# A change to a kernel

A Trainium2 kernel in raw Bass. Each change is traced through the code before it is run; then its result is given, and at the end why.

## The inputs

From the reference program:

~~~python
D_MODEL = 1024
BATCH = 1
SEQ = 256
DEPTH = 2
GRID_W = 64
CTX_LEN = 256
N_MIXERS = 2
N_MAMBA = (DEPTH + 1) // 2
N_HYENA = DEPTH // 2
DEEPNORM_ALPHA = (2 * DEPTH) ** 0.25
DEEPNORM_BETA = (8 * DEPTH) ** -0.25
LN_EPS = 1e-5
RMS_EPS = 1e-5
SSM_INNER = 2 * D_MODEL
SSM_HEAD_DIM = 64
SSM_HEADS = SSM_INNER // SSM_HEAD_DIM
SSM_GROUPS = 4
SSM_STATE = 128
SSM_CHUNK = 128
SSM_CONV = 3
SSM_CONV_DIM = SSM_INNER + 2 * SSM_GROUPS * SSM_STATE
SSM_IN_DIM = SSM_INNER + SSM_CONV_DIM + 2 * SSM_HEADS
HYENA_ORDER = 2
HYENA_SHORT = 3
HYENA_EMB = 33
HYENA_FF = 64
HYENA_INNER_MLPS = 2
HYENA_STEEP_DECAY = 0.3
HYENA_GENTLE_DECAY = 1.5
HYENA_TARGET = 1e-2
HYENA_NORM_EPS = 1e-6
PEER_HEADS = 8
PEER_NKEYS = 128
PEER_EXPERTS = PEER_NKEYS * PEER_NKEYS
PEER_DK = 256
PEER_TOPK = 16
PEER_BLOCK = 128
kernel_name = 'hybrid_ssd_hyena_peer_dit'
~~~

The reference program's inputs, by name, type and shape:

~~~text
x: float32 [1, 256, 1024]
c: float32 [1, 1024]
ctx: float32 [1, 256, 1024]
c_ctx: float32 [1024]
ada_w: float32 [2, 1024, 6144]
ada_b: float32 [2, 6144]
ln_g: float32 [2, 2, 1024]
ln_b: float32 [2, 2, 1024]
m_w_in: float32 [1, 1024, 5184]
m_conv_w: float32 [1, 3, 3, 3072]
m_conv_b: float32 [1, 3072]
m_a_log: float32 [1, 2, 32]
m_dt_bias: float32 [1, 2, 32]
m_d: float32 [1, 32]
m_norm_w: float32 [1, 2048]
m_w_out: float32 [1, 2048, 1024]
h_w_in: float32 [1, 1024, 3072]
h_conv_w: float32 [1, 3, 3072]
h_conv_b: float32 [1, 3072]
h_f_w1: float32 [1, 33, 64]
h_f_b1: float32 [1, 64]
h_f_w2: float32 [1, 2, 64, 64]
h_f_b2: float32 [1, 2, 64]
h_f_w3: float32 [1, 64, 4096]
h_freq: float32 [1, 64]
h_bias: float32 [1, 2, 1024]
h_w_out: float32 [1, 1024, 1024]
p_wq: float32 [2, 1024, 2048]
p_k1: float32 [2, 8, 128, 128]
p_k2: float32 [2, 8, 128, 128]
p_u: float32 [2, 16384, 1024]
p_v: float32 [2, 16384, 1024]
~~~

## The kernel

This version passes the check below. Parts that the changes do not touch are left out, as marked.

~~~python
import math
from contextlib import ExitStack
import concourse.bass as bass
from concourse import mybir
F32 = mybir.dt.float32
F32R = mybir.dt.float32r
U32 = mybir.dt.uint32
ACT = mybir.ActivationFunctionType
ALU = mybir.AluOpType
AX = mybir.AxisListType
P = 128
D = 1024
KD = D // P
T = 256
TT = T // P
GRID_W = 64
ROWS = T // GRID_W
DEPTH = 2
ALPHA = (2 * DEPTH) ** 0.25
EPS = 1e-5
INNER = 2 * D
HEADS = 32
HD = 64
GROUPS = 4
HPG = HEADS // GROUPS
GW = HPG * HD
XBC_CT = (INNER + 2 * GROUPS * P) // P
CTX_CT = XBC_CT - GROUPS
GATES = (2, 5)
PARTS = 6
ADA_FIRST = (KD - 2, 0)
ADA_TILES = PARTS * KD
FRONT_ROWS = 5
Z_DOTS = (4, 2, 4, 2, 4, 2, 4, 2)
CONV_TILES = (16, 17, 18, 19, 0, 1, 2, 3, 4, 5, 6, 7, 20, 21, 8, 9, 10, 11, 12, 13, 14, 15, 22, 23)
CONV_WITH_CTX = tuple(q for q, ct in enumerate(CONV_TILES) if ct < CTX_CT)
OUT_LATE = INNER // P - 4
CONV_DOTS = (1, 1, 2, 3, 4, 5, 6, 7)
WEIGH_FIRST = (16, 18, 20, 23)
ORDER = 2
HY_EPS = 1e-6
HY_FF = 64
HY_EMB = 33
PH = 8
NK = 128
TOPK = 16
HALVED = 5
NROW = 2 * PH
BLK = 256
RING = 4
HYENA_RING = 5
# ... lines 52 to 58 stand in the diff
UVR = 8
DIAG = 8
LOWEST = -3.0e38
V_CW, V_CB, V_NW = 0, 216, 240
V_HCW, V_HCB, V_HB, V_C, V_AB = 256, 328, 352, 368, 384
V_LAG = V_AB + DEPTH * ADA_TILES
V_LNG = V_LAG + TT
V_LNB = V_LNG + 2 * DEPTH * KD
V_COLS = V_LNB + 2 * DEPTH * KD
C_ID, C_LE, C_GE, C_LT, C_GT, C_ONE, C_IOTA = range(7)
H_FWD, H_INV, H_COLS = 0, 4 * P, 8 * P
FC_WS, FC_WD, FC_W1, FC_COLS = 1536, 1664, 1792, 1920
PIECES = 2 * ORDER
SPECTRA = ((0, 256, 0), (P, 256, 0), (1024, P, 1), (512 + P, 256, 1), (1280, P, 0))
(DC_F0, DC_F1, DC_F2, DC_B1, DC_B0, DC_B3, DC_IF2, DC_IF3, DC_IB2, DC_IB3, DC_TF2, DC_TB3) = range(12)
class BankPlan:
    def __init__(self):
        self.count = [0] * 8
        self.where = {}
    def use(self, key, bank):
        assert key not in self.where, key
        self.where[key] = (bank, self.count[bank], 0)
        self.count[bank] += 1
    def loop(self, rounds, uses):
        per = [sum(b == bank for _, b in uses) for bank in range(8)]
        seen = [0] * 8
        for key, bank in uses:
            assert key not in self.where, key
            self.where[key] = (bank, self.count[bank] + seen[bank], per[bank])
            seen[bank] += 1
        for bank in range(8):
            self.count[bank] += rounds * per[bank]
    def __call__(self, key, i=0):
        bank, base, per = self.where[key]
        return bank, base + i * per if per else base
class Ring:
    def __init__(self, buffers, loaded):
        self.buffers, self.loaded = buffers, loaded
        self.blocks, self.done = [], []
    def add(self, block, done):
        self.blocks.append(block)
        self.done.append(done)
        return self, len(self.blocks) - 1
    def slot(self, n):
        return n % len(self.buffers), 16 * (n // len(self.buffers) + 1)
class Chain:
    def __init__(self, sem):
        self.sem, self.n = sem, 0
    def __call__(self, instruction):
        instruction.then_inc(self.sem, 1)
        self.n += 1
        return self.n
def build_program(nc, A, out):
    ctx = ExitStack()
    with ctx:
        build_in(nc, A, out, ctx)
def build_in(nc, A, out, ctx):
    sems = {}
    def sem(name):
        if name not in sems:
            sems[name] = ctx.enter_context(nc.semaphore(name))
        return sems[name]
    def sb(scope, name, shape, dt=F32):
        return scope.enter_context(nc.sbuf_tensor(name, shape, dt))
    cst = sb(ctx, "constants", [P, 7, P])
    vec = sb(ctx, "channel_vectors", [P, V_COLS])
    xres = sb(ctx, "x_residual", [P, TT, D])
    wring = [sb(ctx, f"weight_block{s}", [P, 2048]) for s in range(RING)]
    lnb = sb(ctx, "ln_gain_bias", [P, 2, D])
    gate = [sb(ctx, f"gate{j}", [P, D]) for j in range(2)]
    s_col = sb(ctx, "silu_c_columns", [P, KD, 2])
    silu_and_products = sb(ctx, "silu_c_row_and_products", [P, 2 * D])
    s_row, dotj = (silu_and_products[:, j * D:(j + 1) * D] for j in range(2))
    ada = [sb(ctx, f"modulation_columns{l}", [P, PARTS, KD]) for l in range(DEPTH)]
    ada_c = sb(ctx, "context_modulation_columns", [P, 2, KD])
    lnt = sb(ctx, "layer_norm_tmp", [P, 2, 512])
    small = sb(ctx, "layer_norm_small", [P, TT, 24])
    folded = sb(ctx, "folded_bias", [P, KD])
    banks = ctx.enter_context(nc.psum_tensor("bank", [P, 8, 512], F32))
    ps = [banks[:, b, :] for b in range(8)]
# ... lines 139 to 328 left out
    for t in range(TT):
        for j in range(2):
            plan.use(("hhT", t, j), 4 * t + j)
    def plan_vtok(o, h):
        for j in (2 * h, 2 * h + 1):
            plan.use(("vtok", o, j), j % 2)
    def plan_vs(o, h):
        for n in (2 * h, 2 * h + 1):
            plan.use(("vs", o, n, 0), 2 + 2 * (n % 2))
            plan.use(("vs", o, n, 1), 3 + 2 * (n % 2))
    def plan_inv(o, h):
        for c in (2 * h, 2 * h + 1):
            plan.use(("inv", o, c), c % 2)
    for i, b in enumerate(HYENA_BLOCKS):
        plan.use(("hu", b), 6 + i % 2)
        if i in (4, 6, 9, 10):
            plan_vtok(*((0, 0), (0, 1), (1, 0), (1, 1))[(4, 6, 9, 10).index(i)])
        if i in (5, 6, 10, 11):
            plan_vs(*((0, 0), (0, 1), (1, 0), (1, 1))[(5, 6, 10, 11).index(i)])
        if i in (7, 8):
            plan_inv(0, i - 7)
        if i == 8:
            for h in range(2):
                plan.use(("gate", 1, 0, h), 2 + h)
    plan_inv(1, 0)
    plan_inv(1, 1)
    for h in range(2):
        plan.use(("gate", 1, 1, h), 4 + h)
    for j in range(4):
        plan.use(("hout", j), (6, 7, 0, 1)[j])
    plan_peer(1)
    weight_ring = Ring(wring, [sem(f"weight_block{s}_loaded") for s in range(RING)])
    query_rings = [Ring([w], [sem(f"query_block{b}_loaded")]) for b, w in ((4, late_scores), (5, fc), (6, silu_and_products))]
    hyena_ring = Ring(hring, [sem(f"hyena_weight_block{s}_loaded") for s in range(HYENA_RING)])
    def columns(name, b):
        return A[name][b].rearrange("p (k c) -> p k c", k=KD)
    def rows(name, b):
        return A[name][b].rearrange("p (k c) -> p k c", k=2)
    place = {}
    w_used = sem("weight_blocks_used")
    used = [0]
    def by_count():
        used[0] += 1
        return w_used, used[0]
    def by_bank(key):
        b, n = plan(key)
        return full[b], n + 1
    def stage(name, b0, aps, done, ring=weight_ring):
        for n, ap in enumerate(aps):
            place[name, b0 + n] = ring.add(ap, done(b0 + n))
    def split_done(name, n):
        return sem("weights_lo"), SPLIT[name] + 2 * (n + 1)
    ada_dots = [4 * FRONT_ROWS]
    def stage_ada(l, b0, b1, ring=weight_ring):
        for b in range(b0, b1):
            ada_dots[0] += 2
            place[f"ada{l}_rows", b] = ring.add(rows(f"ada_rows{l}", b), (sem("modulation_rows_used"), ada_dots[0]))
    stage("ada0", 0, [columns("ada_shift", b) for b in range(3)], lambda n: by_bank("ada0") if n == 2 else by_count())
    for n in range(XBC_CT // 2):
        stage("xbc", n, [columns("m_in_blocks", INNER // BLK + CONV_TILES[2 * n] // 2)], lambda n: split_done("xbc", n))
        if 1 <= n < 5:
            stage_ada(1, n - 1, n)
    stage_ada(0, 5, 9)
    staged = 9
    for b in range(8):
        stage("z", b, [columns("m_in_blocks", b)], lambda n: by_bank(("z", n)))
        upto = 9 + sum(Z_DOTS[:b + 1]) // 2
        stage_ada(0, staged, upto)
        staged = upto
    for b in range(8):
        stage("mout", b, [rows("m_out_blocks", b)], lambda n: split_done("mout", n))
        if b >= 4:
            stage_ada(1, b, b + 1)
    def stage_queries(l):
        for b in range(8):
            if (l, b) == (0, HALVED):
                continue
            ring = query_rings[b - 4] if b == 4 or l and 4 < b < 7 else weight_ring
            stage(("wq", l), b, [columns(f"wq_blocks{l}", b)], lambda n: by_bank((f"q{n}", l, 1) if n <= 1 else ("q", l, n)), ring)
    stage_queries(0)
# ... lines 409 to 417 stand in the diff
    phase = sem("phase_ended")
    def phase_end(eng, n):
        eng.drain().then_inc(phase, 1)
        eng.wait_ge(phase, 5 * n)
    def wait_read(eng, key, i=0):
        b, n = plan(key, i)
        eng.wait_ge(read[b], n + 1)
    def wait_full(eng, key, i=0):
        b, n = plan(key, i)
        eng.wait_ge(full[b], n + 1)
        return b
    def unit(l, s_, k):
        n = l * UNITS + s_ * TOPK + k
        return n, n % UVR, 16 * (n // UVR + 1)
    def turns(s_):
        if s_ < PSTEPS - 1:
            return [(k, PAIR) for k in range(0, TOPK, PAIR)]
        return [(k, PAIR) for k in range(0, TOPK - PAIR, PAIR)] + [(k, 1) for k in range(TOPK - PAIR, TOPK)]
    def turn(l, s_, k):
        return unit(l, s_, k)[0] // PAIR + l * (PAIR - 1) + (k % PAIR if s_ == PSTEPS - 1 else 0)
    def half_block(name, q):
        ring, n = place[name, q // 2]
        w = ring.buffers[ring.slot(n)[0]]
        if name == "mout":
            return w[:, (q % 2) * D:(q % 2 + 1) * D].rearrange("p (k c) -> p k c", k=KD)
        return w[:, :].rearrange("p (k c) -> p k c", k=KD)[:, :, (q % 2) * P:(q % 2 + 1) * P]
    def block_in(eng, at):
        ring, n = at
        slot, loaded = ring.slot(n)
        eng.wait_ge(ring.loaded[slot], loaded)
        return ring.buffers[slot]
    def weights_lo(eng, tt, name, hi, lo, q):
        eng.wait_ge(sem("weights_hi"), SPLIT[name] + q + 1)
        j = q % len(hi)
        tt(lo[j][:, :, :], half_block(name, q), hi[j][:, :, :].bitcast(F32), ALU.subtract).then_inc(sem("weights_lo"), 1)
    def conv_tile(q):
        return CONV_TILES[q]
    def conv_tap(q, i, j):
        c = V_CW + (3 * i + j) * 24 + conv_tile(q)
        return vec[:, c:c + 1]
    block = ctx.enter_context(nc.Block())
    @block.sync
    def _(sp):
        sp.dma_start(vec[:], A["channel_vectors"]).then_inc(sem("vectors_in"), 16)
        def weights(n0, n1, ring=weight_ring):
            for n in range(n0, n1):
                if n >= len(ring.buffers):
                    sp.wait_ge(*ring.done[n - len(ring.buffers)])
                slot = ring.slot(n)[0]
                k = ring.blocks[n].shape[1]
                dst = ring.buffers[slot][:, :].rearrange("p (k c) -> p k c", k=k)
                sp.dma_start(dst, ring.blocks[n]).then_inc(ring.loaded[slot], 16)
        def at(*key):
            return place[key][1]
        def ln_rows(l, j):
            sp.wait_ge(sem("norms_applied"), TT * (2 * l + j))
            sp.dma_start(lnb[:, 0, :], A["ln_g"][l, j].partition_broadcast(P)).then_inc(sem("ln_rows_in"), 16)
            sp.dma_start(lnb[:, 1, :], A["ln_b"][l, j].partition_broadcast(P)).then_inc(sem("ln_rows_in"), 16)
        def ln_row(l):
            sp.wait_ge(sem("norms_applied"), TT * (2 * l + 1))
            sp.dma_start(lnb[0:1, 0, :], A["ln_g"][l, 1:2, :]).then_inc(sem("ln_row_in"), 16)
            sp.dma_start(lnb[0:1, 1, :], A["ln_b"][l, 1:2, :]).then_inc(sem("ln_row_in"), 16)
        weights(0, 1)
        sp.dma_start(c_rows[0], A["c"].rearrange("o d -> (o d)").partition_broadcast(P)).then_inc(sem("c_rows_in"), 16)
        sp.dma_start(c_rows[1], A["c_ctx"].partition_broadcast(P)).then_inc(sem("c_rows_in"), 16)
        def front(b):
            sp.dma_start(front_rows[b], rows("ada_rows0", b)).then_inc(sem(f"front_rows{b}_in"), 16)
        front(1)
        weights(1, 2)
        front(2)
        weights(2, 3)
        front(3)
        front(4)
        front(0)
        sp.dma_start(wdt, A["dt_weights"].rearrange("p (k c) -> p k c", k=KD)).then_inc(sem("dt_weights_in"), 16)
        sp.dma_start(hT[:, :, :], A["tokens_T"].rearrange("p (k t) -> p k t", k=KD)).then_inc(sem("tokens_in"), 16)
        weights(3, 4)
        sp.dma_start(dtb[:], A["m_dt_bias"].rearrange("o a b -> (a b) o")).then_inc(sem("dt_in"), 16)
        sp.dma_start(cst[:], A["constants"].rearrange("p (a b) -> p a b", a=7)).then_inc(sem("constants_in"), 16)
        sp.dma_start(aneg[:], A["m_a_log"].rearrange("o a b -> (o a b)").partition_broadcast(P)).then_inc(sem("scan_rows_in"), 16)
        sp.dma_start(dskip[:], A["m_d"].rearrange("o b -> (o b)").partition_broadcast(P)).then_inc(sem("scan_rows_in"), 16)
        weights(4, at("ada0_rows", 5))
        sp.wait_ge(sem("mixer_input_lo"), KD)
        for dst, src in [
            (fv[:, 0:1], A["h_f_b1"].rearrange("o f -> f o")), (fv[:, 1:2], A["h_f_b2"][0, 0:1, :].rearrange("o f -> f o")),
            (fv[:, 2:3], A["h_f_b2"][0, 1:2, :].rearrange("o f -> f o")), (fv[:, 3:4], A["h_freq"].rearrange("o f -> f o")),
            (fw1, A["h_f_w1"][0]), (fw2, A["h_f_w2"][0].rearrange("j a b -> a j b")), (feat, A["filter_features"]),
        ]:
            sp.dma_start(dst, src).then_inc(sem("filter_network_in"), 16)
        sp.dma_start(xres[:], A["x"].rearrange("o (t p) d -> p (o t) d", p=P)).then_inc(sem("x_in"), 16)
        weights(at("ada0_rows", 5), at("z", 0))
        sp.wait_ge(sem("x_weighted_first_used"), 2)
        ln_rows(0, 0)
        weights(at("z", 0), at("mout", 1) + 1)
        sp.wait_ge(sem("sine"), 3)
        sp.dma_start(hdram, hid[:, 0, :]).then_inc(sem("hidden_stored"), 16)
        weights(at("mout", 1) + 1, at(("wq", 0), 3) + 1)
        def peer(l):
            sp.dma_start(kT[:, :, :], A["p_keys_T"][l].rearrange("p (r k) -> p r k", r=NROW)).then_inc(sem("keys_in"), 16)
            weights(l, l + 1, query_rings[0])
            if l == 0:
                sp.dma_start(fc[:, 0:FC_COLS], A["filter_constants"]).then_inc(sem("filter_in"), 16)
# ... lines 520 to 527 stand in the diff
                        wait_read(sp, ("mout", 2 * t + h))
                for h in range(2):
                    src = columns("wq_blocks0", HALVED)
                    sp.dma_start(query_half(h), src[:, 4 * h:4 * h + 4, :]).then_inc(sem("query_halves_in"), 16)
            weights(at(("wq", l), 7 if l else HALVED + 1), at(("wq", l), 7) + 1)
            ln_row(l)
        phase_end(sp, 1)
        peer(0)
        def filter_piece(m):
            h, o = divmod(m, 2)
            if m == 0:
                sp.wait_ge(sem("experts_chosen"), PH)
            else:
                wait_full(sp, ("hflt", m - 1, TT - 1, 0))
                wait_full(sp, ("hflt", m - 1, TT - 1, 1))
                sp.wait_ge(sem("lag_decay"), TT * h)
            c = A["h_f_w3"][0][:, o * 2 * D:(o + 1) * 2 * D].rearrange("p (s c) -> p s c", s=2)
            for side in range(2):
                sp.dma_start(w3[:, side, :, :], halves(c[:, side, h * 512:(h + 1) * 512])).then_inc(sem("filter_weights_in"), 16)
            if o == 0:
                sp.dma_start(delta, A["decay_rates"][h * 512:(h + 1) * 512].partition_broadcast(P).rearrange("p (r c) -> p r c", r=2)).then_inc(sem("decay_rates_in"), 16)
        for m in range(PIECES):
            filter_piece(m)
        n, slot, landed = unit(0, PSTEPS - 1, TOPK - 1)
        sp.wait_ge(uv_loaded[slot], landed)
        for j in range(HYENA_RING):
            sp.wait_ge(sem("combined"), n - UVR + 1 + j + 1)
            weights(j, j + 1, hyena_ring)
        phase_end(sp, 2)
        weights(HYENA_RING, 8, hyena_ring)
        sp.dma_start(hc[:], A["hyena_constants"]).then_inc(sem("hyena_in"), 16)
        weights(8, len(hyena_ring.blocks), hyena_ring)
        ln_rows(1, 0)
        sp.wait_ge(sem("spectrum_done"), 8 * ORDER)
        weights(at(("wq", 1), 0), at(("wq", 1), 3) + 1)
        wait_full(sp, ("hout", 1))
        peer(1)
        for t in range(TT):
            for h in range(2):
                sp.wait_ge(sem("out_halves"), 2 * t + h + 1)
                sp.dma_start(out[0, t * P:(t + 1) * P, h * 512:(h + 1) * 512], xres[:, t, h * 512:(h + 1) * 512]).then_inc(sem("out_stored"), 16)
        sp.wait_ge(sem("out_stored"), 64)
    @block.tensor
    def _(pe):
        mm = nc.tensor.matmul
        def begin(key, i=0):
            b, n = plan(key, i)
            pe.wait_ge(read[b], n)
            return b
        def filter_network(j):
            b = begin(("hid", j))
            if j == 0:
                pe.wait_ge(sem("filter_network_in"), 112)
                last = mm(ps[b][0:HY_FF, 0:T], fw1, feat, start=True, stop=True)
            else:
                pe.wait_ge(sem("sine"), j)
                last = mm(ps[b][0:HY_FF, 0:T], fw2[:, j - 1, :], hid[:, 0, :], start=True, stop=True)
            last.then_inc(full[b], 1)
        def gate_rows(l, j):
            pe.wait_ge(sem("gate_diagonals"), 2 * l + j + 1)
            diagonals = gdiag[:, :] if l else diagonal0[j]
            for h in range(2):
                b = begin(("gate", l, j, h))
                mm(ps[b][:, :], cst[:, C_ONE, :], diagonals[:, h * 512:(h + 1) * 512], start=True, stop=True).then_inc(full[b], 1)
        pe.wait_ge(sem("silu_c"), 1)
        b = begin("ada0")
        for n in range(3):
            w = block_in(pe, place["ada0", n])
            for c in range(2):
                o = 2 * (2 * n + c)
                for k in range(KD):
                    last = mm(ps[b][:, o:o + 2], w[:, k * BLK + c * P:k * BLK + (c + 1) * P], s_col[:, k, :],
                              start=(k == 0), stop=(k == KD - 1))
            if n < 2:
                last.then_inc(w_used, 1)
        last.then_inc(full[b], 1)
        def step_rows():
            pe.wait_ge(sem("dt_weights_lo"), 1)
            b = begin("dt_rows")
            for k in range(KD):
# ... lines 608 to 811 left out
        def peer(l):
# ... lines 813 to 840 left out
            def combine(s_, k):
                n, slot, _ = unit(l, s_, k)
# ... lines 843 to 959 left out
        def signal_spectrum(o, h):
# ... lines 961 to 964 left out
            for n in (2 * h, 2 * h + 1):
                f = n % 2
                for part in range(2):
                    col = H_FWD + (2 * part + f) * P
                    b = begin(("vs", o, n, part))
                    mm(ps[b][:, :], hc[:, col:col + P], vtok[:, part ^ f, h * 512:(h + 1) * 512], start=True, stop=True).then_inc(full[b], 1)
# ... lines 971 to 1032 left out
    def _(pool):
        phase_end(pool, 1)
        def peer(l):
            for s_ in range(PSTEPS):
                for k in range(TOPK):
# ... lines 1038 to 1041 left out
                    n, slot, _ = unit(l, s_, k)
# ... lines 1043 to 1051 left out
    def _(act):
# ... lines 1053 to 1359 left out
    def _(dve):
# ... lines 1361 to 1368 left out
        def modulation_dot(l, m, row=0):
            b, half_ = divmod(m - ADA_FIRST[l], 2)
            if l == 0 and b < FRONT_ROWS:
                dve.wait_ge(sem(f"front_rows{b}_in"), 16)
                weights_ = front_rows[b][:, half_, :]
            else:
                weights_ = block_in(dve, place[f"ada{l}_rows", b])[:, half_ * D:(half_ + 1) * D]
            if ada_dots_done[0] < 2:
                dve.wait_ge(sem("silu_c_rows"), ada_dots_done[0] + 1)
            if ada_dots_done[0]:
                dve.wait_ge(sem("modulation_rows_used"), ada_dots_done[0])
            o = ada_c if row else ada[l]
            stt(dotj[:, :], weights_, 1.0, c_rows[row], ALU.mult, ALU.mult,
                accum_out=o[:, m // KD, m % KD:m % KD + 1]).then_inc(sem("modulation_rows_used"), 1)
            ada_dots_done[0] += 1
        def modulation_bias(l, part):
            dve.wait_ge(sem("modulation_rows_used"), ada_dots_done[0])
            o = V_AB + l * ADA_TILES + part * KD
            after(step(stt(ada[l][:, part, :], ada[l][:, part, :], 1.0 if part in (1, 4) else 0.0, vec[:, o:o + KD], ALU.add, ALU.add)))
        def fold_gain(l, pair):
            o = KD * (2 * l + pair - 1)
            shift, scale = ada[l][:, 3 * pair, :], ada[l][:, 3 * pair + 1, :]
            after(step(tt(folded[:, :], scale, vec[:, V_LNB + o:V_LNB + o + KD], ALU.mult)))
            step(tt(shift, shift, folded[:, :], ALU.add))
            after(step(tt(scale, scale, vec[:, V_LNG + o:V_LNG + o + KD], ALU.mult)))
        def gate_diagonal(l, j):
            dve.wait_ge(sem("modulation_rows_used"), ada_dots_done[0])
# ... lines 1396 to 1426 left out
        for m in (*range(KD, 2 * KD), KD - 2, KD - 1):
            for row in range(2):
                modulation_dot(0, m, row)
        o = V_AB + KD
        dve.wait_ge(sem("modulation_rows_used"), ada_dots_done[0])
# ... lines 1432 to 1504 left out
        for q in range(XBC_CT):
# ... lines 1506 to 1527 left out
            for i, j in [(1, 0), (1, 2), (0, 1), (2, 1), (0, 0), (0, 2), (2, 0), (2, 2)]:
                if ctx_taps:
                    _, jj = ctx_taps.pop(0)
# ... lines 1531 to 1546 left out
            for m, at_tile in enumerate(CONV_DOTS):
                if at_tile == q:
                    modulation_dot(1, m)
# ... lines 1550 to 1579 left out
        for i in range(2 * GROUPS):
# ... lines 1581 to 1605 left out
            modulation_dot(0, 2 * KD + i)
# ... lines 1607 to 1610 left out
        modulation_bias(0, 2)
# ... lines 1612 to 1629 left out
        for j in range(8):
# ... lines 1631 to 1636 left out
            for m in range(3 * KD + sum(Z_DOTS[:j]), 3 * KD + sum(Z_DOTS[:j + 1])):
                modulation_dot(0, m)
                if m % KD == KD - 1:
                    modulation_bias(0, m // KD)
                    if m // KD == 4:
                        fold_gain(0, 1)
# ... lines 1643 to 1712 left out
        for k in range(4, INNER // P):
# ... lines 1714 to 1718 left out
            if k >= 8:
                modulation_dot(1, k)
# ... lines 1721 to 1723 left out
        def peer(l, keys):
# ... lines 1725 to 1773 left out
            def choose_first():
# ... lines 1775 to 1780 left out
                for h in range(2):
# ... lines 1782 to 1794 left out
                    for a in range(2):
                        part = each[:, 8 * a:8 * a + 8, :]
                        n = step(tt(part, part, topf[:, a, :].unsqueeze(1).to_broadcast([P, 8, TOPK]), ALU.mult))
# ... lines 1798 to 1830 left out
                after(step(V.reciprocal(rsn[:, i, :], rsn[:, i, :])))
            def filter_spectrum(m, i):
                h, o = divmod(m, 2)
                b = wait_full(dve, ("hspec", m, i))
                tt(halves(spectrum(o, i, slice(h * 512, (h + 1) * 512))), halves(ps[b]), rsn, ALU.mult).then_inc(read[b], 1)
            def filters(m, second, k):
                if not second and k in (6, 10):
                    filter_sides(m, (k - 6) // 4)
                elif second and k == 0:
                    filter_norm(m)
                elif second and k in (2, 4):
                    filter_reciprocal(m, k // 2 - 1)
                if second and k >= 6 and k % PAIR == 0:
                    filter_spectrum(m, (k - 6) // 2)
            if l == 0:
                ln_stats(l, 0, 1, keys)
            choose_first()
            if l:
                ln_stats(l, 0, 1, keys)
            ln_norm(l, 0, 1)
            modulate_tile(("tT", l), tT, l, 1, 1)
            for s_ in range(PSTEPS):
                t = s_ // PH
                if s_ % PH == 0:
                    for h in range(2):
                        wait_full(dve, ("tn", l, t, h))
                rows_t = banks[:, 4 + 2 * t:6 + 2 * t, :].rearrange("p b c -> p (b c)")
                if s_ == 0:
                    gates_of(0)
                for k, width in turns(s_):
                    for j in range(width):
                        n, slot, loaded = unit(l, s_, k + j)
                        dve.wait_ge(uv_loaded[slot], loaded)
                        if n:
                            dve.wait_ge(sem("dots_done"), n)
                        stt(prod[:, :], uv[slot][:, 0:D], 1.0, rows_t, ALU.mult, ALU.mult,
                            accum_out=dots[:, s_, k + j:k + j + 1]).then_inc(sem("dots_done"), 1)
                    n = k // PAIR
                    if s_ == 0 and 1 <= n < 5:
                        for piece in range(2):
                            choose(1, 2 * (n - 1) + piece)
                    elif s_ == 1 and n < 4:
                        for piece in range(2):
                            choose(2, 2 * n + piece)
                    elif 0 < s_ < PH and n < 4:
                        choose(s_ + 1, 4 + n)
                    elif 0 < s_ < PH - 1:
                        choose(s_ + 2, n - 4)
                    elif s_ == PH - 1:
                        for piece in range(2):
                            choose(s_ + 2, 2 * (n - 4) + piece)
                    elif s_ >= PH and s_ + 2 < PSTEPS:
                        choose(s_ + 2, n)
                    weigh_experts(s_, k, width)
                    if s_ in (3, 4) and k == 2:
                        ln_apply(l, 0, s_ - 3)
                    if l == 0 and s_ == PSTEPS - 2 and k == 2:
                        for part in range(2):
                            modulation_bias(1, part)
                        fold_gain(1, 0)
                    if s_ == PH and k == 2:
                        for h in range(2):
                            wait_read(dve, ("gate", l, 1, h))
                    if s_ == PH and k in (4, 8):
                        ln_part(l, (k - 4) // 4)
                    if s_ == PH and k == 12:
                        ln_variance(l)
                    if l and s_ == PH + 1 and k == 4:
                        ln_last(0)
                    if l == 0 and s_ == PH + 1 and k == 14:
                        ln_norm(l, 1, 0)
                    if l == 0 and s_ >= PH:
                        filters(*divmod(s_ - PH, 2), k)
                if s_ < PSTEPS - 1:
                    gates_of(s_ + 1)
                if s_ % PH == PH - 1:
                    for h in range(2):
                        dve.drain().then_inc(read[4 + 2 * t + h], 1)
        peer(0, [("mout", j) for j in range(4)])
        modulate_tile(("hhT",), hhT, 1, 0, 0)
# ... lines 1911 to 1918 stand in the diff
            for c in range(2):
                ct = 2 * m + c
                u, o = hub[i % 2][:, c, :], hyena_u(ct)
                def tap(j):
                    return vec[:, V_HCW + 24 * j + ct:V_HCW + 24 * j + ct + 1]
                n = step(stt(o[:, 1:T], u[:, 0:T - 1], tap(0), o[:, 1:T], ALU.mult, ALU.add))
# ... lines 1925 to 1933 stand in the diff
                    dve.wait_ge(sem("hyena_conv"), j + 1)
                else:
                    dve.wait_ge(sem("order_done"), 2 * (j + 1))
                    wait_full(dve, ("vtok", o - 1, j))
            v, folded_ = hv[:, 4 * h:4 * h + 4, :], hsd[:, 4 * h:4 * h + 4, :]
            near, far = v[:, :, 0:P], v[:, :, T - 1:P - 1:-1]
            tt(folded_[:, :, 0:P], near, far, ALU.add)
            tt(folded_[:, :, P:T], near, far, ALU.subtract).then_inc(sem("signal_folded"), 1)
        def spectrum_products(o, h):
            for n in (2 * h, 2 * h + 1):
                fr = n % 2
                c = slice(h * 512, (h + 1) * 512)
                if o + n:
                    dve.wait_ge(sem("spectrum_done"), 8 * o + 2 * n)
                b0 = wait_full(dve, ("vs", o, n, 0))
                b1 = wait_full(dve, ("vs", o, n, 1))
                fa, fb, fg = spectrum(o, fr, c), spectrum(o, 2 + fr, c), spectrum(o, 4 if fr == 0 else 1, c)
                step(tt(ytm[:, 0, :], ps[b0][:, :], fa, ALU.mult))
                tt(ytm[:, 2, :], ps[b0][:, :], fb, ALU.mult).then_inc(read[b0], 1)
                k = step(tt(ytm[:, 1, :], ps[b1][:, :], fb, ALU.mult))
                tt(ytm[:, 3, :], ps[b1][:, :], fg, ALU.mult).then_inc(read[b1], 1)
                after(k)
                tt(Yf[:, fr, c], ytm[:, 0, :], ytm[:, 1, :], ALU.subtract).then_inc(sem("spectrum_done"), 1)
                wait_read(dve, ("vs", o, n, 0))
                wait_read(dve, ("vs", o, n, 1))
                tt(Yf[:, 2 + fr, c], ytm[:, 2, :], ytm[:, 3, :], ALU.add).then_inc(sem("spectrum_done"), 1)
        def order_gate(o, h):
            for c2 in (2 * h, 2 * h + 1):
                if o + c2:
                    dve.wait_ge(sem("order_done"), 8 * o + 2 * c2)
                b = wait_full(dve, ("inv", o, c2))
                for c in range(2):
                    ct = 2 * c2 + c
                    last = stt(hyf[:, c, :], hsd[:, ct, :], vec[:, V_HB + 8 * o + ct:V_HB + 8 * o + ct + 1], ps[b][:, c * T:(c + 1) * T], ALU.mult, ALU.add)
                    if c == 0:
                        k = step(last)
                last.then_inc(read[b], 1)
                after(k)
                wait_read(dve, ("inv", o, c2))
                even, odd = hyf[:, :, 0:P], hyf[:, :, P:T]
                step(tt(hyt[:, :, 0:P], even, odd, ALU.add))
                k = step(tt(hyt[:, :, T - 1:P - 1:-1], even, odd, ALU.subtract))
                after(k)
                stt(hv[:, 2 * c2:2 * c2 + 2, :], hyt, 0.5, hx[:, 8 * o + 2 * c2:8 * o + 2 * c2 + 2, :], ALU.mult, ALU.mult).then_inc(sem("order_done"), 2)
        for i in range(6):
            hyena_block(i)
            if i in (1, 3):
                fold_signal(0, i // 2)
            if i < TT:
                ln_apply(0, 1, i)
            if i == 4:
                modulation_bias(1, 2)
                gate_diagonal(1, 0)
        spectrum_products(0, 0)
        hyena_block(6)
        spectrum_products(0, 1)
        hyena_block(7)
        order_gate(0, 0)
        fold_signal(1, 0)
        hyena_block(8)
        order_gate(0, 1)
        fold_signal(1, 1)
        hyena_block(9)
        hyena_block(10)
        spectrum_products(1, 0)
        hyena_block(11)
# ... lines 2000 to 2009 stand in the diff
        ln_stats(1, 1, 1, [("peer_out", 1, j) for j in range(4)])
        ln_last(1)
def filter_tables(np):
    tok, frq = np.arange(T), np.concatenate([np.arange(0, T, 2), np.arange(1, T, 2)])
    ang = 2 * np.pi * np.outer(tok, frq) / (2 * T)
    alt = (-1.0) ** tok
    re, im = np.cos(ang), -np.sin(ang)
    fi, c0 = im.copy(), re[:, :P].copy()
    fi[:, 0] = alt
    c0[:, 0] = alt
    def parts(m):
        return m.reshape(-1, P, m.shape[1]).transpose(1, 0, 2).reshape(P, -1)
    ws, wd, half = (np.full((P, P), 0.5) for _ in range(3))
    ws[0], wd[0] = 1.0, 0.0
    return np.ascontiguousarray(np.concatenate([parts(re), parts(fi), parts(im[:, :P]), parts(c0), ws, wd, half], axis=1).astype(np.float32))
def dft_tables(np):
    n = 2 * T
    mid, even, odd = np.arange(P) + 0.5, np.arange(0, T, 2), np.arange(1, T, 2)
    alt = (-1.0) ** np.arange(P)
    angles = [2 * np.pi * np.outer(mid, k) / n for k in (even, odd)]
    forward = [np.cos(a) for a in angles] + [-np.sin(a) for a in angles]
    forward[2][:, 0] = -alt
    twice_inverse = [m.T * 4.0 / n for m in forward]
    for m in (twice_inverse[0], twice_inverse[2]):
        m[0] *= 0.5
    return np.ascontiguousarray(np.concatenate(forward + twice_inverse, axis=1).astype(np.float32))
def shape_constants(np):
    f32 = np.float32
    i = np.arange(P)
    u, t = i[:, None], i[None, :]
    mats = [u == t, u <= t, u >= t, u < t, u > t, np.ones((P, P)), np.broadcast_to(t, (P, P))]
    tl = np.linspace(0.0, 1.0, T, dtype=f32)
    bands = (HY_EMB - 1) // 2
    ang = (f32(2.0 * math.pi) * np.arange(T, dtype=f32) / f32(T)).astype(f32)
    fb = np.linspace(1e-4, bands - 1, bands, dtype=f32)
    arg = (fb[:, None] * ang[None, :]).astype(f32).astype(np.float64)
    feats = np.concatenate([tl[None, :], np.cos(arg), -np.sin(arg)], axis=0).astype(f32)
    rates = np.abs(np.linspace(math.log(1e-2) / 1.5, math.log(1e-2) / 0.3, D, dtype=f32))
    return {
        "constants": np.ascontiguousarray(np.concatenate([np.asarray(m, f32) for m in mats], axis=1)),
        "hyena_constants": dft_tables(np),
        "filter_constants": filter_tables(np),
        "filter_features": np.ascontiguousarray(feats),
        "lag_times": np.ascontiguousarray(-tl.reshape(TT, P)),
        "decay_rates": rates.astype(f32),
    }
def channel_columns(np, given):
    def columns(a):
        return a.reshape(-1, P)
    return np.ascontiguousarray(np.concatenate([columns(given[n]) for n in (
        "m_conv_w", "m_conv_b", "m_norm_w", "h_conv_w", "h_conv_b", "h_bias", "c", "c_ctx", "ada_b", "lag_times", "ln_g", "ln_b")]).T)
def column_blocks(np, w):
    return np.ascontiguousarray(w.reshape(KD, P, -1, BLK).transpose(2, 1, 0, 3)).reshape(-1, P, KD * BLK)
def row_blocks(np, w):
    return np.ascontiguousarray(w.reshape(-1, 2, P, w.shape[1]).transpose(0, 2, 1, 3)).reshape(-1, P, 2 * w.shape[1])
INPUTS = ["x", "c", "ctx", "c_ctx", "ada_w", "ada_b", "ln_g", "ln_b", "m_w_in", "m_conv_w", "m_conv_b", "m_a_log",
          "m_dt_bias", "m_d", "m_norm_w", "m_w_out", "h_w_in", "h_conv_w", "h_conv_b", "h_f_w1", "h_f_b1", "h_f_w2",
          "h_f_b2", "h_f_w3", "h_freq", "h_bias", "h_w_out", "p_wq", "p_k1", "p_k2", "p_u", "p_v"]
def kernel(**inputs):
    import numpy as np
    import concourse.bacc as bacc
    from concourse.bass_utils import run_bass_kernel_spmd as run
    nc = bacc.Bacc("TRN2", target_bir_lowering=False, num_devices=1)
    arrays, aps = {}, {}
    given = {n: np.ascontiguousarray(inputs[n]) for n in INPUTS} | shape_constants(np)
    given["channel_vectors"] = channel_columns(np, given)
    tokens = np.concatenate([given.pop("ctx")[0], given["x"][0]], axis=0)
    given["tokens_T"] = np.ascontiguousarray(tokens.reshape(2 * T, KD, P).transpose(2, 1, 0)).reshape(P, KD * 2 * T)
    w = given["m_w_in"][0][:, INNER + XBC_CT * P:]
    given["dt_weights"] = np.ascontiguousarray(w.reshape(KD, P, 2 * HEADS).transpose(1, 0, 2)).reshape(P, KD * 2 * HEADS)
    for l in range(DEPTH):
        given[f"ada_rows{l}"] = row_blocks(np, given["ada_w"][l].T[ADA_FIRST[l] * P:])
        given[f"wq_blocks{l}"] = column_blocks(np, given["p_wq"][l])
    given["ada_shift"] = column_blocks(np, given["ada_w"][0][:, 0:ADA_FIRST[0] * P])
    given["m_in_blocks"] = column_blocks(np, given["m_w_in"][0][:, 0:INNER + XBC_CT * P])
    given["m_out_blocks"] = row_blocks(np, given["m_w_out"][0])
    given["h_in_blocks"] = column_blocks(np, given["h_w_in"][0])
    given["h_out_blocks"] = row_blocks(np, given["h_w_out"][0])
    for name in ("m_conv_w", "m_conv_b", "m_norm_w", "h_conv_w", "h_conv_b", "h_bias", "ada_b", "lag_times",
                 "ada_w", "p_wq", "m_w_in", "m_w_out", "h_w_in", "h_w_out"):
# ... lines 2090 to 2102 left out
~~~

## The check

Each version is built for the chip and then run in the instruction-level simulator with its race detector on. The run must end, and the outputs must be finite and agree with the reference within bounds. A version can fail by a data race, a semaphore race, a deadlock, NaN or inf, wrong values, a read of memory that it has not written, or a refusal by the build. The simulator fills memory that was never written with NaN and refuses most reads of bytes that still belong to an earlier tile. The race detector takes semaphore waits and drains, with what follows from them, as order. Queue order serves between TensorE's matmuls and transposes, except in the row-tile case below; on another engine it does not order a compute instruction's write after an earlier compute instruction's read, whatever the distance. It also counts as data races, when nothing orders them, two engines on one PSUM bank and 32-partition quadrant, reads included; two matmuls from different row tiles of one tiling mode into one bank and quadrant; and two Pool instructions in which different Q7 cores both read or both write the same 16 partitions, the cores being counted from each operand's start partition. A wait on an engine's compute instruction covers its earlier compute instructions. Most reads of SBUF or PSUM bytes last written under another tensor's name are refused, padding included.

## Change 1, to the kernel above

~~~diff
--- before.py
+++ after.py
@@ -52,7 +52,8 @@
 SPLIT = {"xbc": 0, "mout": XBC_CT}
 EARLY_BLOCKS = 2
 HYENA_BLOCKS = (8, 9, 10, 11, 0, 1, 2, 3, 4, 5, 6, 7)
-HYENA_DOTS = (2, 2, 2, 2, 3, 3, 3, 3, 3, 3, 3, 3)
+HYENA_DOTS = (2,) * 12
+DOTS_BEFORE, DOTS_LAST = (1, 3), 4
 PSTEPS = TT * PH
 UNITS = PSTEPS * TOPK
 PAIR = 2
@@ -409,9 +410,10 @@
     staged = 8
     for i, b in enumerate(HYENA_BLOCKS):
         stage("hin", b, [columns("h_in_blocks", b)], lambda n: by_bank(("hu", n)), hyena_ring)
-        upto = 8 + (sum(HYENA_DOTS[:i + 1]) + 1) // 2
+        upto = 8 + (sum(DOTS_BEFORE) + sum(HYENA_DOTS[:i + 1]) + 1) // 2
         stage_ada(1, staged, upto, hyena_ring)
         staged = upto
+    stage_ada(1, staged, staged + DOTS_LAST // 2, hyena_ring)
     stage("hout", 0, [rows("h_out_blocks", b) for b in range(4)], lambda n: by_bank(("hout", 3)), hyena_ring)
     stage_queries(1)
     uv_loaded = [sem(f"expert_rows{j}_loaded") for j in range(UVR)]
@@ -520,8 +522,9 @@
                 sp.wait_ge(sem("hidden_stored"), 16)
                 sp.dma_start(hidden, hdram).then_inc(sem("filter_in"), 16)
             else:
-                for ring in query_rings[1:]:
-                    weights(0, 1, ring)
+                weights(0, 1, query_rings[1])
+                sp.wait_ge(sem("modulation_rows_used"), ada_dots[0])
+                weights(0, 1, query_rings[2])
             if l == 0:
                 for t in range(TT):
                     for h in range(2):
@@ -1911,8 +1914,14 @@
         phase_end(dve, 2)
         ln_stats(0, 1, 1, [("peer_out", 0, j) for j in range(4)])
         ln_norm(0, 1, 1)
+        dots1 = [2 * KD]
+        def hyena_dots(count):
+            for _ in range(count):
+                modulation_dot(1, dots1[0])
+                dots1[0] += 1
+        hyena_dots(DOTS_BEFORE[0])
         modulate_tile(("hhT",), hhT, 1, 0, 1)
-        dots1 = [2 * KD]
+        hyena_dots(DOTS_BEFORE[1])
         def hyena_block(i):
             m = HYENA_BLOCKS[i]
             wait_read(dve, ("hu", m))
@@ -1925,9 +1934,7 @@
                 after(n)
                 last = stt(o[:, 0:T - 1], u[:, 1:T], tap(2), o[:, 0:T - 1], ALU.mult, ALU.add)
             last.then_inc(sem("hyena_conv"), 1)
-            for _ in range(HYENA_DOTS[i]):
-                modulation_dot(1, dots1[0])
-                dots1[0] += 1
+            hyena_dots(HYENA_DOTS[i])
         def fold_signal(o, h):
             for j in (2 * h, 2 * h + 1):
                 if o == 0:
@@ -2000,10 +2007,12 @@
         spectrum_products(1, 1)
         order_gate(1, 0)
         order_gate(1, 1)
-        for part in range(3, PARTS):
+        for part in (3, 4):
             modulation_bias(1, part)
+        fold_gain(1, 1)
+        hyena_dots(DOTS_LAST)
+        modulation_bias(1, 5)
         gate_diagonal(1, 1)
-        fold_gain(1, 1)
         ln_stats(1, 0, 0, [("hout", j) for j in range(4)])
         ln_norm(1, 0, 0)
         peer(1, [("hout", j) for j in range(4)])
~~~

### Trace

1. The hunks, in order.
   - `HYENA_DOTS` becomes twelve 2s, and `DOTS_BEFORE` (1, 3) and `DOTS_LAST` 4 are new.
   - The staging of `ada1` rows in `hyena_ring` moves: two more blocks early, and a tail call for the last two before `hout`.
   - SP in `peer(1)`: a wait on `modulation_rows_used` before the load of `query_rings[2]`, whose buffer is `silu_and_products`.
   - DVE: one dot before `modulate_tile(("hhT",), hhT, 1, 0, 1)` and three after.
   - `hyena_block` calls the helper.
   - DVE's end: biases 3 and 4, `fold_gain(1, 1)`, four dots, bias 5, `gate_diagonal(1, 1)`.

2. Dot totals. Old: 4·2 + 8·3 = 32. New: 1 + 3 + 24 + 4 = 32, so `m` runs 16 to 47 and `b = m // 2` runs 8 to 23. Staging: `upto = 8 + (4 + 2(i+1) + 1) // 2 = 11 + i`. Trip 0 stages 8, 9 and 10; trip 1 stages 11; trip 11 stages 21; the tail stages 22 and 23. Every block gets one `place` entry, and none is asked for outside 24 blocks.

3. Ring positions with five slots: 0 hin8, 1 a8, 2 a9, 3 a10, 4 hin9, 5 a11, 6 hin10, 7 a12, and so on. For i ≥ 1, hin is at 2i+2 and a(10+i) at 2i+3. The end is 24 hin7, 25 a21, 26 a22, 27 a23, 28–31 hout. The total stays 32. The first dots use positions 1 and 2, which the loop `for j in range(HYENA_RING)` issues before `phase_end(sp, 2)`; `block_in` waits for value 16 on their slot semaphores.

4. Are the release counts still right? `ada_dots` starts at 20 and grows 2 per block in staging order. Before the hyena blocks it is 20 + 32 + 16 = 68. So a8 is released at 70, a9 at 72, a23 at 100. DVE has likewise done 20 front dots, 32 other layer-0 dots and 16 of layer 1 by then, in matching order. Dots 16 and 17 bring it to 70, and the last to 100. Counts agree.

5. Can the ring deadlock? Position p waits for `done[p-5]`. hin at index i ≥ 4 waits for a(7+i), whose dots follow `hyena_block(i-3)`. a(10+i) waits for hin(i-2)'s bank.
   - First trips: position 5 waits for hu 8, position 6 for a8's dots, which DVE does before any `hu`. Position 8 waits for a10's, after block 0.
   - Middle: `hu` at i=9 needs block 6 on DVE, which follows `spectrum_products(0, 0)`; that needs `vs` planned at i=5. At i=11 it needs block 8, which follows `order_gate(0, 0)` and `fold_signal(1, 0)`; `inv(0, 0)` is planned at i=7. Each edge points back.

6. The ring's tail is tighter. Position 26 waits for a19's dots (block 9), 27 for hin6, 28 for a20's, 29 for hu 7, 30 for a21's (block 11), 31 for a22's. The last comes only after `order_gate(1, 1)` on DVE. Does DVE need anything SP issues after 31 to get there? SP's later work is `ln_rows(1, 0)`, the `wq` loads, `peer(1)` and the output stores. The order gates need `inv`, from `hc` and `Yf`, both earlier. The four dots need only positions 26 and 27. No cycle closes.

7. `silu_and_products` holds `s_row` and `dotj`. The old order had all dots before `order_gate(1, 0)` and `order_gate(1, 1)`, so SP's `wait_full(sp, ("hout", 1))` covered them. Now four come after. Does the load of `wq` block 6 overwrite a live `dotj`? The new `sp.wait_ge(sem("modulation_rows_used"), ada_dots[0])` waits for 100, and `ada_dots[0]` is final when the SP body is traced. Increment 100 is the last dot's completion. Only `modulation_dot` increments this semaphore in the printed lines. The write is ordered.

8. Does that wait hang SP? SP reaches it after `hout` 1 is full; by then position 31 and so a22's dots are done. a23's two dots need position 27, issued earlier. It ends.

9. Another overwrite: a23 in slot 2 is now read after `order_gate(1, 1)`, and `hout` 1 does not cover it, because 31 waits only for a22's dots. The wait on `combined` per `j` before each hyena prefetch points at `hring[j]` lying over expert rows slot j; the definition is left out. Those rows are next written by Pool for layer 1, after indices that DVE chooses in `peer(1)`, behind the dots on DVE's queue. The other `peer(1)` loads go to `kT`, `late_scores`, `fc`, the weight ring and `lnb`. Nothing printed puts any of these on slot 2.

10. Biases. Part 2 (`m` 16–23) is used at i == 4, when 4 + 10 = 14 dots, through `m` 29, are done. Parts 3 and 4 need `m` through 39; by block 11, 28 dots through 43 are done. `modulation_bias` waits for `ada_dots_done[0]`, here 96. Part 5 (40–47) comes after `hyena_dots(DOTS_LAST)`, with a wait for 100. All columns exist before they are biased.

11. `fold_gain(1, 1)` moves before the last dots. Its inputs are parts 3 and 4, each closed by `after(step(...))`, and it ends with an `after` on its last step. The four dots write part 5 columns and `dotj` only, which are disjoint. `gate_diagonal(1, 1)` still follows bias 5 and the `after` in it.

12. Same-queue hazards on DVE: each dot waits for all earlier `modulation_rows_used` increments before rewriting `dotj`, so write after write is ordered by semaphore. The Trainium skill's VectorE page says a following op can see stale data without a semaphore; here there is one. The early dots beside `ln_norm` and `modulate_tile` touch `ada[1]` part 2, `dotj` and ring slots; `modulate_tile` takes part 0 and 1 columns, biased in `peer(0)`.

13. Names: `hyena_dots` and `dots1` are defined before use in the DVE body; no operand shape changes, and no space is added.

14. Weighing: counts, ring order and release values agree, and no cycle was found. The riskiest new access is the four late dots writing `dotj` against SP's load of `silu_and_products`; the added wait for 100 closes it. The remaining doubt is where the left-out lines place `hring`. The forecast is that it passes.

Verdict before the run: it passes the check (chance of passing: 87 in 100).

### Result

The version passed the check. It also gave the right result on a Trainium2 chip.

## Why change 1 passed

A near version failed with a data race:

~~~text
RaceCondition: Single-core race (core 0)
WRITE(silu_c_row_and_products) without proper synchronization with prior op READ(silu_c_row_and_products) which is DVE instruction #1757, but this WRITE is only synchronized with DVE instructions through #1755. The current op is SDMA packets on HWDGE queue of SP (qSPDynamicHW) engines 0,1,2,3,4,5,6,7,8,9,10,11,12,13,14,15 (#146 on engine 0).
[cut]
~~~

From that version to this one:

~~~diff
--- before.py
+++ after.py
@@ -523,6 +523,7 @@
                 sp.dma_start(hidden, hdram).then_inc(sem("filter_in"), 16)
             else:
-                for ring in query_rings[1:]:
-                    weights(0, 1, ring)
+                weights(0, 1, query_rings[1])
+                sp.wait_ge(sem("modulation_rows_used"), ada_dots[0])
+                weights(0, 1, query_rings[2])
             if l == 0:
                 for t in range(TT):
~~~

The weakest place is `silu_and_products`. It backs `s_row` and `dotj`, and it is also the buffer of `query_rings[2]`, into which SP loads `wq` block 6 of layer 1. The change moves four dots, `hyena_dots(DOTS_LAST)`, behind `order_gate(1, 1)` on DVE.

`modulation_rows_used` stands at 20 + 32 + 16 = 68 before the 32 hyena dots, so the last dot makes 100. `ada_dots[0]` is also 100 once staging ends. `sp.wait_ge(sem("modulation_rows_used"), ada_dots[0])` therefore holds the load until the last dot completes.

The near version lacked that line. Before the load, SP had waited for these dots only through ring position 31, released by a22's dots at 98. Dots 99 and 100, on a23, stayed unordered.

The message fits: a DMA on SP's queue writes `silu_c_row_and_products`, ordered through #1755 but not #1757. Likely #1755 is dot 98 and #1757 is dot 100, and the read is of `s_row` through `c_rows[0]`, whose definition is left out.

The deciding rule, from the check and the message, is that an overwrite by one engine's DMA of bytes that another engine's compute instruction reads needs a wait, or what follows from waits and drains, that covers the last reader. Before the change no dot followed `order_gate(1, 0)` and `order_gate(1, 1)`, so `wait_full(sp, ("hout", 1))` sufficed.

The trace in hindsight. The forecast was right. Step 7 decided it, with step 4's count of 100 and step 8's finding that SP had already passed a22's dots. Step 7 framed the hazard as overwriting `dotj`, while the message reports a read, likely of `s_row`; the same wait orders both. Steps 7 and 8 together leave only a23's two dots exposed without the new wait. Step 9 rested on left-out lines for where `hring` lies, and step 12 for what `modulate_tile` takes. The pass settles step 9's doubt for the simulator, and the chip run gave the right result, though one correct run does not prove that every schedule is ordered.

To carry over. When the last uses of a scratch buffer move later on one engine, recheck each load that reuses the buffer: count the semaphore value of the final use and find the wait before the load that reaches it.
